# A change to a kernel

A Trainium2 kernel in raw Bass. Each change is traced through the code before it is run; then its result is given, and at the end why.

## The inputs

From the reference program:

~~~python
D_MODEL = 2048
BATCH = 1
SEQ = 256
DEPTH = 1
S5_GROUP_CH = 16
S5_STATE = 64
S5_WIDTH = D_MODEL
S5_GROUPS = S5_WIDTH // S5_GROUP_CH
DT_MIN = 1e-3
DT_MAX = 1e-1
DN_QK_HEADS = 16
DN_V_HEADS = 32
DN_HEAD_DIM = 128
DN_KEY_WIDTH = DN_QK_HEADS * DN_HEAD_DIM
DN_VALUE_WIDTH = DN_V_HEADS * DN_HEAD_DIM
DN_CONV_CH = 2 * DN_KEY_WIDTH + DN_VALUE_WIDTH
DN_CONV = 4
DN_CHUNK = 64
N_EXPERTS = 32
TOP_K = 4
D_EXPERT = 512
SWIGLU_LIMIT = 7.0
SWIGLU_ALPHA = 1.702
MOE_BLOCK = 128
DEEPNORM_ALPHA = (2 * DEPTH) ** 0.25
DEEPNORM_BETA = (8 * DEPTH) ** -0.25
LN_EPS = 1e-5
RMS_EPS = 1e-6
L2_EPS = 1e-6
S5_MAX_REAL = -1e-4
OFF_S5 = 0
OFF_QKV = OFF_S5 + S5_WIDTH
OFF_Z = OFF_QKV + DN_CONV_CH
OFF_BETA = OFF_Z + DN_VALUE_WIDTH
OFF_DECAY = OFF_BETA + DN_V_HEADS
OFF_GATE_S5 = OFF_DECAY + DN_V_HEADS
OFF_GATE_DN = OFF_GATE_S5 + D_MODEL
IN_COLS = OFF_GATE_DN + D_MODEL
kernel_name = 'hybrid_s5_gdn_moe_deepnorm'
~~~

The reference program's inputs, by name, type and shape:

~~~text
x: float32 [1, 256, 2048]
w_in: float32 [1, 2048, 18496]
dn_conv_w: float32 [1, 8192, 4]
dn_a_log: float32 [1, 32]
dn_dt_bias: float32 [1, 32]
dn_norm_w: float32 [1, 128]
w_dn_out: float32 [1, 4096, 2048]
s5_lam_re: float32 [1, 128, 64]
s5_lam_im: float32 [1, 128, 64]
s5_log_dt: float32 [1, 128]
s5_b_re: float32 [1, 128, 64, 16]
s5_b_im: float32 [1, 128, 64, 16]
s5_c_re: float32 [1, 128, 16, 64]
s5_c_im: float32 [1, 128, 16, 64]
s5_d: float32 [1, 128, 16]
w_glu_a: float32 [1, 2048, 2048]
w_glu_b: float32 [1, 2048, 2048]
w_mix_out: float32 [1, 2048, 2048]
ln1_g: float32 [1, 2048]
ln1_b: float32 [1, 2048]
w_router: float32 [1, 2048, 32]
b_router: float32 [1, 32]
w_gate: float32 [1, 32, 2048, 512]
b_gate: float32 [1, 32, 512]
w_up: float32 [1, 32, 2048, 512]
b_up: float32 [1, 32, 512]
w_down: float32 [1, 32, 512, 2048]
b_down: float32 [1, 32, 2048]
ln2_g: float32 [1, 2048]
ln2_b: float32 [1, 2048]
~~~

## The kernel

This version passes the check below. Parts that the changes do not touch are left out, as marked.

~~~python
import math
from contextlib import ExitStack
import concourse.bass as bass
from concourse import mybir
ALU = mybir.AluOpType
ACT = mybir.ActivationFunctionType
F32 = mybir.dt.float32
I32 = mybir.dt.int32
AX_X = mybir.AxisListType.X
P = 128
T = 256
MT = T // P
D = 2048
KD = D // P
SC = 256
RING = 3
H_V, H_QK = 32, 16
GROUPS = 8
GV, GQ = H_V // GROUPS, H_QK // GROUPS
LEVELS = 7
OFF_Q = 2048
OFF_K = OFF_Q + H_QK * P
OFF_V = OFF_K + H_QK * P
OFF_Z = OFF_V + H_V * P
OFF_BD = OFF_Z + H_V * P
OFF_GS5 = OFF_BD + 2 * H_V
OFF_GDN = OFF_GS5 + D
STEPS = 64
NCH = T // STEPS
NJ = 64
N_E, TOP_K, F_E = 32, 4, 512
KF = F_E // P
ALPHA = 2.0 ** 0.25
LIMIT, SW_ALPHA = 7.0, 1.702
LN_EPS, RMS_EPS, L2_EPS = 1e-5, 1e-6, 1e-6
TWO_PI = 2.0 * math.pi
TWO_PI_HI = 6.28125
TWO_PI_LO = TWO_PI - TWO_PI_HI
PI_SAFE = 3.1415925
S_GROUP = 0
S_U = S_GROUP + 6 * GROUPS
S_DN = S_U + 8
S_GLU = S_DN + 24
S_MIX = S_GLU + 24
U_USE = 2 * GROUPS
DN_USE = U_USE + 3
GLU_USE = DN_USE + 8
GS5_USE = U_USE + 2
MIX_USE = (GLU_USE + 8, GLU_USE + 8, GS5_USE + 8)
def build(nc, x, w_in, conv_w, a_log, dt_bias, norm_w, w_dn, lam_re, lam_im, log_dt, b_re, b_im, c_re, c_im,
          d_skip, w_glu_a, w_glu_b, w_mix, ln1_g, ln1_b, w_router, b_router, w_gate, b_gate, w_up, b_up,
          w_down, b_down, ln2_g, ln2_b, out):
    ds = bass.ds
    with ExitStack() as ctx:
        def sb(name, shape, dt=F32):
            return ctx.enter_context(nc.sbuf_tensor(name, shape, dt))
        def sem(name):
            return ctx.enter_context(nc.semaphore(name))
        ps = [ctx.enter_context(nc.psum_tensor(f"bank{i}", [P, 512], F32)) for i in range(8)]
        ident = sb("ident", [P, P])
        masks = sb("masks", [P, 8 * P])
        upper = masks[:, 0:P]
        ones = sb("ones", [P, P])
# ... lines 64 to 84 left out
        ARENA = 51000
        arena = sb("arena", [P, ARENA])
        def at(off, *dims):
            n = 1
            for d in dims:
                n *= d
            assert off + n <= ARENA, (off, dims)
            v = arena[:, off:off + n]
            if len(dims) == 1:
                return v
            names = "abcde"[:len(dims)]
            return v.rearrange(f"p ({' '.join(names)}) -> p {' '.join(names)}",
                               **{names[i]: dims[i] for i in range(1, len(dims))})
        ring = at(0, RING, KD, SC)
        XT = 12288
        xT = at(XT, KD, T)
        OT = 16384
        oT = at(OT, H_V, T)
        SH = 24576
# ... lines 104 to 116 left out
        R = at(SH + 7936, GV, P)
# ... lines 118 to 131 left out
        SS = at(SS0, STEPS + 1, 2, NJ)
        BT0 = SS0 + (STEPS + 1) * 2 * NJ
        BT = at(BT0, 2, KD, P)
        CT = at(BT0 + 4096, 2, KD, P)
        MG = BT0 + 8192
        mg = at(MG, KD, T)
        TM = MG + 4096
        Arr = at(TM, 2, NJ)
        Aim = at(TM + 128, 2, NJ)
        m1 = at(TM + 256, 2, NJ)
        m2 = at(TM + 384, 2, NJ)
# ... lines 143 to 154 left out
        h1 = at(SH, MT, D)
        acc = at(SH + 4096, MT, D)
        lnrow = at(XT, 2, D)
        h1T = at(XT, KD, T)
        GW = at(SH + 8192, KD, F_E)
        UW = at(SH + 16384, KD, F_E)
        DW = at(OT, KF, D)
# ... lines 162 to 166 left out
        brow = at(6144, 2, F_E)
        wr = at(7168, KD, N_E)
        ln2row = at(8192, 2, D)
        rt = at(TM, 8, MT, N_E)
        wt = rt[:, 0]
        rm = sb("rm", [P, 8, MT])
        wtT = at(TM + 512, T)[0:N_E]
        const_ready = sem("const_ready")
        load_free, scan_begun = sem("load_free"), sem("scan_begun")
        pro_loaded = sem("pro_loaded")
        slot_loaded = [sem(f"slot{i}_loaded") for i in range(RING)]
        bank_ready = [sem(f"bank{i}_ready") for i in range(3)]
        bank_taken = [sem(f"bank{i}_taken") for i in range(3)]
        xt_ready, xt_taken = sem("xt_ready"), sem("xt_taken")
        bd_ready, glog_ready, gcum_ready, prologue_done = (sem("bd_ready"), sem("glog_ready"), sem("gcum_ready"),
                                                           sem("prologue_done"))
        sp_in, sp_done, kd_in, kd_out = sem("sp_in"), sem("sp_done"), sem("kd_in"), sem("kd_out")
        s5_dve, s5_act, ln_act, rev_ready = sem("s5_dve"), sem("s5_act"), sem("ln_act"), sem("rev_ready")
# ... lines 185 to 198 left out
        s5_loaded, s5_tr, s5_trc, s5_step = sem("s5_loaded"), sem("s5_tr"), sem("s5_trc"), sem("s5_step")
        uch_ready = sem("uch_ready")
        bu_ready, bu_taken, chunk_filled, scan_done = (sem("bu_ready"), sem("bu_taken"), sem("chunk_filled"),
                                                       sem("scan_done"))
        y_ready, y_taken, gd_ready, merged_ready = sem("y_ready"), sem("y_taken"), sem("gd_ready"), sem("merged_ready")
        gelu_done = sem("gelu_done")
        glu_ready, glu_used = sem("glu_ready"), sem("glu_used")
        x_loaded, ln_loaded, ln_step = sem("x_loaded"), sem("ln_loaded"), sem("ln_step")
        h1_ready, ht_ready, ht_taken, logit_ready, wt_ready, wtt_ready, wtt_taken = (
            sem("h1_ready"), sem("ht_ready"), sem("ht_taken"), sem("logit_ready"), sem("wt_ready"),
            sem("wtt_ready"), sem("wtt_taken"))
        rt_loaded, rexp_in, rexp_out = sem("rt_loaded"), sem("rexp_in"), sem("rexp_out")
        bd2_ready, acc0_ready = sem("bd2_ready"), sem("acc0_ready")
        gw_loaded, uw_loaded, dw_loaded, brow_loaded = (sem("gw_loaded"), sem("uw_loaded"), sem("dw_loaded"),
                                                        sem("brow_loaded"))
        gate_done, gate_taken, up_done, up_taken = sem("gate_done"), sem("gate_taken"), sem("up_done"), sem("up_taken")
        sig_ready, hb_ready = sem("sig_ready"), sem("hb_ready")
        htr_ready, htr_taken = sem("htr_ready"), sem("htr_taken")
        dn_ready = [sem(f"down_bank{i}_ready") for i in range(2)]
        dn_taken = [sem(f"down_bank{i}_taken") for i in range(2)]
        ln2_loaded, out_ready, out_done = sem("ln2_loaded"), sem("out_ready"), sem("out_done")
        def in_rows(w):
            return w.rearrange("(p k) n -> p k n", k=KD)
        def tile_rows(w):
            return w.rearrange("(k p) n -> p k n", p=P)
        block = ctx.enter_context(nc.Block())
        @block.sync
        def _(sp):
# ... lines 227 to 231 left out
            sp.dma_start(normw, norm_w.rearrange("(p o) -> p o", o=1)).then_inc(pro_loaded, 16)
            def load_slot(buf, src, bank, taken):
                sp.wait_ge(bank_taken[bank], taken)
                sp.sem_inc(load_free, 1)
                sp.dma_start(ring[:, buf], src).then_inc(slot_loaded[buf], 16)
# ... lines 237 to 248 left out
            for c, cc in enumerate((c_re, c_im)):
                sp.dma_start(craw[:, c], cc.rearrange("(k a) q n -> (a q) k n", k=KD)).then_inc(s5_loaded, 16)
            sp.dma_start(dsk, d_skip.rearrange("(k a) q -> (a q) k", k=KD), allow_slow_non_contiguous=True).then_inc(s5_loaded, 16)
            with sp.Fori(0, 2) as q:
                for r in range(3):
# ... lines 254 to 266 left out
            sp.wait_ge(phase_done[2], 4)
            sp.dma_start(h1, x[0].rearrange("(m p) d -> p m d", p=P)).then_inc(x_loaded, 16)
            sp.dma_start(lnrow[:, 0], ln1_g.partition_broadcast(P)).then_inc(ln_loaded, 16)
            sp.dma_start(lnrow[:, 1], ln1_b.partition_broadcast(P)).then_inc(ln_loaded, 16)
            for r in range(1, 2):
                load_slot((S_MIX + r) % RING, tile_rows(w_mix[:, SC * r:SC * r + SC]), r, MIX_USE[r] + 1)
            with sp.Fori(0, 2) as q:
                for r in range(2, 5):
                    load_slot((S_MIX + r) % RING, tile_rows(w_mix[:, ds(768 * q + SC * r, SC)]), r % 3,
                              MIX_USE[r % 3] + r // 3 + 1 + q)
            def load_gate(e):
                sp.dma_start(GW.rearrange("p k n -> p (k n)"),
                             w_gate[ds(e, 1)].rearrange("o (p k) n -> p (o k n)", k=KD)).then_inc(gw_loaded, 16)
            def load_up(e):
                sp.dma_start(brow[:, 0], b_gate[ds(e, 1)].rearrange("o n -> (o n)").partition_broadcast(P)).then_inc(brow_loaded, 16)
                sp.dma_start(brow[:, 1], b_up[ds(e, 1)].rearrange("o n -> (o n)").partition_broadcast(P)).then_inc(brow_loaded, 16)
                sp.dma_start(UW.rearrange("p k n -> p (k n)"),
                             w_up[ds(e, 1)].rearrange("o (p k) n -> p (o k n)", k=KD)).then_inc(uw_loaded, 16)
            def load_down(e):
                sp.dma_start(DW.rearrange("p k n -> p (k n)"),
                             w_down[ds(e, 1)].rearrange("o (p k) n -> p (o k n)", k=KF)).then_inc(dw_loaded, 16)
            load_gate(0)
            sp.wait_ge(phase_done[3], 4)
            sp.dma_start(wr, w_router.rearrange("(p k) e -> p k e", k=KD)).then_inc(rt_loaded, 16)
            sp.dma_start(rt[:, 7, 0], b_router.partition_broadcast(P)).then_inc(rt_loaded, 16)
            sp.dma_start(rt[:, 7, 1], b_router.partition_broadcast(P)).then_inc(rt_loaded, 16)
            sp.dma_start(bdn[0:N_E, :], b_down).then_inc(rt_loaded, 16)
            load_up(0)
            sp.dma_start(ln2row[:, 0], ln2_g.partition_broadcast(P)).then_inc(ln2_loaded, 16)
            sp.dma_start(ln2row[:, 1], ln2_b.partition_broadcast(P)).then_inc(ln2_loaded, 16)
            with sp.Fori(0, N_E - 1) as e:
                sp.wait_ge(gate_done, e + 1)
                sp.sem_inc(load_free, 1)
                load_gate(e + 1)
                sp.wait_ge(dn_taken[1], 4 * e + 1)
                sp.sem_inc(load_free, 1)
                load_down(e)
                sp.wait_ge(up_taken, 2 * e + 2)
                sp.sem_inc(load_free, 1)
                load_up(e + 1)
            sp.wait_ge(dn_taken[1], 4 * N_E - 3)
            load_down(N_E - 1)
            for m in range(MT):
                sp.wait_ge(out_ready, m + 1)
                sp.dma_start(out[0, m * P:m * P + P, :], h1[:, m]).then_inc(out_done, 16)
            sp.wait_ge(out_done, 32)
        @block.gpsimd
        def _(pool):
# ... lines 315 to 349 left out
            pool.drain()
            g.tensor_scalar(halfmask[:, 0:1], halfmask[:, 1:2], -1.0, 1.0, ALU.mult, ALU.add).then_inc(const_ready, 1)
            with pool.Fori(0, GROUPS) as gi:
                for c in range(2):
# ... lines 354 to 374 left out
                g.tensor_tensor(qd.rearrange("p (b r) d -> p b r d", r=2),
                                qkT[:, 0, :, P:T].unsqueeze(2).to_broadcast([P, GQ, 2, P]),
                                Eg.rearrange("p (b r) d -> p b r d", r=2), ALU.mult)
                pool.drain()
                pool.sem_inc(aux_ready, 1)
            pool.sem_inc(phase_done[0], 1)
            pool.wait_ge(s5_step, 4)
            g.memset(SS[:, 0], 0.0)
            pool.drain()
            with pool.Fori(0, NCH) as ch:
                pool.wait_ge(chunk_filled, ch + 1)
                pool.sem_inc(scan_begun, 1)
                with pool.Fori(0, STEPS) as t:
                    prev = SS[:, ds(t, 1)].rearrange("p o c j -> p (o c) j")
                    cur = SS[:, ds(t + 1, 1)].rearrange("p o c j -> p (o c) j")
                    g.tensor_tensor(m1, Arr, prev, ALU.mult)
                    g.tensor_tensor(m2[:, 0], Aim[:, 0], SS[:, ds(t, 1), 1].rearrange("p o j -> p (o j)"), ALU.mult)
                    g.tensor_tensor(m2[:, 1], Aim[:, 1], SS[:, ds(t, 1), 0].rearrange("p o j -> p (o j)"), ALU.mult)
                    pool.drain()
                    g.tensor_tensor(m1, m1, m2, ALU.add)
                    pool.drain()
                    g.tensor_tensor(cur, cur, m1, ALU.add)
                    pool.drain()
                g.tensor_copy(SS[:, 0], SS[:, STEPS])
                pool.drain()
                pool.sem_inc(scan_done, 1)
            for i in (1, 2, 3):
                pool.sem_inc(phase_done[i], 1)
            pool.wait_ge(phase_done[2], 4)
            g.iota(rt[:, 4], pattern=[[0, MT], [-1, N_E]], base=N_E, channel_multiplier=0,
                   allow_small_or_imprecise_dtypes=True).then_inc(rev_ready, 1)
        @block.tensor
        def _(pe):
            mm, tr = nc.tensor.matmul, nc.tensor.transpose
            pe.wait_ge(pro_loaded, 96)
            pe.wait_ge(const_ready, 1)
            for i in range(8):
# ... lines 412 to 423 left out
            mm(ps[0][:, 0:64], upper, gl2, start=True, stop=True)
            mm(ps[0][:, 64:96], ones[:, :], glog[:, 0], start=True, stop=True).then_inc(gcum_ready, 1)
            pe.wait_ge(prologue_done, 1)
            def project(arrived, buf, bank, use, rhs):
                pe.wait_ge(slot_loaded[buf], arrived)
                pe.wait_ge(bank_taken[bank], use + 1)
                for ct in range(2):
                    for k in range(KD):
                        last = mm(ps[bank][:, ct * T:ct * T + T], ring[:, buf, k, ct * P:ct * P + P], rhs[:, k, :],
                                  start=k == 0, stop=k == KD - 1)
                last.then_inc(bank_ready[bank], 1)
            with pe.Fori(0, GROUPS) as g:
                for r in range(4):
# ... lines 437 to 452 left out
                for c in range(2):
                    pe.wait_ge(gu_ready, 2 * g + c + 1)
                    mm(ps[3 + 2 * c][:, :], ones[:, :], gU[:, c].rearrange("p a t -> p (a t)"),
                       start=True, stop=True).then_inc(gb_ready, 1)
                    for i in range(2):
                        for b in range(GQ):
# ... lines 459 to 510 left out
            def u_slot(s_div, r, use):
                project(16 * (s_div + 1), (S_U + r) % RING, r % 3, use, xT)
# ... lines 513 to 535 left out
            with pe.Fori(0, NCH) as ch:
# ... lines 537 to 547 left out
                for h in range(2):
                    project(16 * ((S_DN // RING + 1) + 2 * ch + h), S_DN % RING, 0, DN_USE + 2 * ch + h, xT)
                    pe.wait_ge(bank_taken[1], DN_USE + 2 * ch + h + 1)
                    for half in range(2):
                        buf = (S_DN + 1 + half) % RING
                        pe.wait_ge(slot_loaded[buf], 16 * ((S_DN + 1 + half) // RING + 1 + 2 * ch + h))
                        for ct in range(2):
                            for k in range(KD):
# ... lines 556 to 558 left out
                    last.then_inc(bank_ready[1], 1)
                pe.wait_ge(scan_done, ch + 1)
                pe.wait_ge(y_taken, ch + 1)
                for k in range(KD):
                    for i in range(4):
# ... lines 564 to 576 left out
            def mix_slot(s16, r, use):
                buf, bank = (S_MIX + r) % RING, 3 + r % 3
                pe.wait_ge(slot_loaded[buf], s16)
                pe.wait_ge(bank_taken[r % 3], use)
                for m in range(MT):
                    for k in range(KD):
                        last = mm(ps[bank][:, m * SC:m * SC + SC], mg[:, k, m * P:m * P + P], ring[:, buf, k, :],
                                  start=k == 0, stop=k == KD - 1)
                last.then_inc(bank_ready[r % 3], 1)
# ... lines 586 to 609 left out
            for m in range(MT):
                for n in range(4):
                    last = mm(ps[(2 + 4 * m + n) % 8][:, :], wtT[:, m * P:m * P + P], bdn[0:N_E, n * 512:n * 512 + 512],
                              start=True, stop=True)
            last.then_inc(bd2_ready, 1)
            pe.wait_ge(acc0_ready, 1)
            def gate(e):
                pe.wait_ge(gw_loaded, 16 * e + 16)
                pe.wait_ge(gate_taken, e + 1)
                for m in range(MT):
                    for k in range(KD):
                        last = mm(ps[m][:, :], h1T[:, k, m * P:m * P + P], GW[:, k, :], start=k == 0, stop=k == KD - 1)
                last.then_inc(gate_done, 1)
            def up(e):
                pe.wait_ge(uw_loaded, 16 * e + 16)
                for m in range(MT):
                    for k in range(KD):
                        last = mm(ps[2 + m][:, :], h1T[:, k, m * P:m * P + P], UW[:, k, :],
                                  start=k == 0, stop=k == KD - 1)
                last.then_inc(up_done, 1)
            def down(e):
                pe.wait_ge(hb_ready, e + 1)
                for m in range(MT):
                    for k in range(KF):
                        last = tr(ps[4 + m][:, k * P:k * P + P], hb[:, m, k::KF], ident[:, :])
                last.then_inc(htr_ready, 1)
                pe.wait_ge(htr_taken, e + 1)
                pe.wait_ge(dw_loaded, 16 * e + 16)
                for n in range(8):
                    pe.wait_ge(dn_taken[n % 2], 4 * e + n // 2 + 1)
                    for k in range(KF):
                        last = mm(ps[6 + n % 2][:, :], hT[:, k, (n // 4) * P:(n // 4) * P + P],
                                  DW[:, k, (n % 4) * 512:(n % 4) * 512 + 512], start=k == 0, stop=k == KF - 1)
                    last.then_inc(dn_ready[n % 2], 1)
            gate(0)
            up(0)
            with pe.Fori(1, N_E) as e:
                gate(e)
                down(e - 1)
                up(e)
            down(N_E - 1)
        @block.scalar
        def _(act):
            A = nc.scalar.activation
            for i in range(0, 8, 2):
                act.wait_ge(xt_ready, i + 1)
                nc.scalar.copy(xT[:, 2 * i:2 * i + 2, :], ps[i][:, :].rearrange("p (k t) -> p k t", k=2)).then_inc(xt_taken, 1)
            act.wait_ge(bd_ready, 1)
            bd = ps[0][:, 0:128].rearrange("p (m c) -> p m c", m=2)
# ... lines 659 to 671 left out
            with act.Fori(0, GROUPS) as g:
# ... lines 673 to 684 left out
                A(rn[:, 0:512], rn[:, 0:512], ACT.Exp, scale=-0.5, bias=lnq)
                A(rn[:, 512:1024], rn[:, 512:1024], ACT.Exp, scale=-0.5).then_inc(rn_ready, 1)
                act.wait_ge(tok_ready, g + 1)
                for c in range(2):
# ... lines 689 to 699 left out
                act.wait_ge(apply_pe, 6 * g + 2)
                nc.scalar.copy(Sst, ps[4][:, :].rearrange("p (a d) -> p a d", a=GV)).then_inc(apply_act, 1)
                act.wait_ge(apply_pe, 6 * g + 3)
                nc.scalar.copy(oT[:, ds(GV * g, GV), 0:P], ps[7][:, :].rearrange("p (a t) -> p a t", a=GV)).then_inc(apply_act, 1)
                act.wait_ge(apply_pe, 6 * g + 6)
                nc.scalar.copy(oT[:, ds(GV * g, GV), P:T], ps[6][:, :].rearrange("p (a t) -> p a t", a=GV)).then_inc(apply_act, 1)
                act.drain()
                A(sq.rearrange("p (a t) -> p a t", a=GV), oT[:, ds(GV * g, GV), :], ACT.Square).then_inc(osq_ready, 1)
# ... lines 708 to 710 left out
                act.drain()
                A(rn, rn, ACT.Exp, scale=-0.5).then_inc(orn_ready, 1)
            act.sem_inc(phase_done[0], 1)
            act.wait_ge(phase_done[0], 4)
            def take_u(bank, use, k):
                act.wait_ge(bank_ready[bank], use + 1)
                nc.scalar.copy(uT[:, k, :], ps[bank][:, :].rearrange("p (k t) -> p k t", k=2)).then_inc(bank_taken[bank], 1)
# ... lines 718 to 732 left out
            for n in range(0, 16):
# ... lines 734 to 736 left out
                if n >= 12:
                    A(dst, src, ACT.Copy, scale=-1.0).then_inc(s5_trc, 1)
                else:
                    nc.scalar.copy(dst, src).then_inc(s5_trc, 1)
            act.sem_inc(bu_taken, 1)
            view = SS[:, 1:STEPS + 1].rearrange("p t c (h k i) -> p h c i k t", h=2, i=4)
            with act.Fori(0, NCH) as ch:
                for c in range(2):
                    for kh in range(2):
                        act.wait_ge(bu_ready, 4 * ch + 2 * c + kh + 1)
                        for i in range(4):
                            nc.scalar.copy(view[:, kh, c, i], ps[4 + i][:, :].rearrange("p (k t) -> p k t", k=8))
# ... lines 749 to 751 left out
                for h in range(2):
                    act.wait_ge(bank_ready[0], DN_USE + 1 + 2 * ch + h)
                    act.wait_ge(merged_ready, 2 * ch + h + 1)
                    A(gdt, ps[0][:, :], ACT.Sigmoid)
                    act.drain()
                    act.sem_inc(bank_taken[0], 1)
                    act.sem_inc(gd_ready, 1)
            act.sem_inc(phase_done[1], 1)
            act.wait_ge(y_taken, NCH + 1)
            for i in range(4):
                last = A(uT[:, 4 * i:4 * i + 4], uT[:, 4 * i:4 * i + 4], ACT.Gelu_apprx_tanh)
            act.drain()
            act.sem_inc(gelu_done, 1)
            with act.Fori(0, 8) as c:
                act.wait_ge(glu_used, c + 1)
                act.wait_ge(bank_ready[1], GLU_USE + c + 1)
                A(ta, ps[1][:, :], ACT.Sigmoid).then_inc(bank_taken[1], 1)
                act.wait_ge(bank_ready[2], GS5_USE + 1 + c)
                A(tb, ps[2][:, :], ACT.Sigmoid).then_inc(bank_taken[2], 1)
                act.drain()
                act.sem_inc(glu_ready, 1)
# ... lines 773 to 782 left out
            for i in range(0, 8, 2):
                act.wait_ge(ht_ready, i + 1)
                nc.scalar.copy(h1T[:, 2 * i:2 * i + 2, :], ps[i][:, :].rearrange("p (k t) -> p k t", k=2)).then_inc(ht_taken, 1)
            for r in range(TOP_K):
                act.wait_ge(rexp_in, r + 1)
                A(rm[:, 4 + r], rm[:, 4 + r], ACT.Exp).then_inc(rexp_out, 1)
            def hidden(e):
                act.wait_ge(gate_taken, e + 2)
                A(sg, gb, ACT.Sigmoid, scale=SW_ALPHA).then_inc(sig_ready, 1)
            def turn(e):
                act.wait_ge(htr_ready, e + 1)
                for m in range(MT):
                    last = nc.scalar.copy(hT[:, :, m * P:m * P + P], ps[4 + m][:, :].rearrange("p (k t) -> p k t", k=KF))
                last.then_inc(htr_taken, 1)
            hidden(0)
            with act.Fori(1, N_E) as e:
                hidden(e)
                turn(e - 1)
            turn(N_E - 1)
            for m in range(MT):
                act.wait_ge(ln_step, MT + m + 1)
                v = stats[:, 50:51]
                A(v, v, ACT.Ln, bias=eps_ln)
                act.drain()
                A(v, v, ACT.Exp, scale=-0.5)
# ... lines 808 to 810 left out
        def _(dve):
            V = nc.vector
# ... lines 813 to 897 left out
                def by_head(v, width):
                    return v.unsqueeze(2).to_broadcast([P, GV, width])
# ... lines 900 to 993 left out
            for c in range(2):
                for g2 in range(2):
                    V.tensor_scalar(cwide[:, c, :, g2, :], craw[:, c], halfmask[:, g2:g2 + 1], None, ALU.mult)
            dve.drain()
            dve.sem_inc(s5_step, 1)
            dve.wait_ge(s5_trc, 16)
            dve.sem_inc(s5_step, 1)
            dve.sem_inc(y_taken, 1)
            dve.sem_inc(merged_ready, 1)
            with dve.Fori(0, NCH) as ch:
                V.tensor_copy(uch, uT[:, :, ds(STEPS * ch, STEPS)]).then_inc(uch_ready, 1)
                for h in range(2):
                    dve.wait_ge(bank_ready[1], DN_USE + 1 + 2 * ch + h)
                    dve.wait_ge(gd_ready, 2 * ch + h + 1)
                    V.tensor_tensor(mg[:, ds(4 * ch + 2 * h, 2), :], ps[1][:, :].rearrange("p (k t) -> p k t", k=2),
                                    gdt.rearrange("p (k t) -> p k t", k=2), ALU.mult)
                    dve.drain()
                    dve.sem_inc(bank_taken[1], 1)
                    dve.sem_inc(merged_ready, 1)
                dve.wait_ge(y_ready, ch + 1)
                for kh in range(2):
                    uv = uT[:, kh * 8:kh * 8 + 8, ds(STEPS * ch, STEPS)]
# ... lines 1016 to 1037 left out
            def take_mix(r, use, cols):
                dve.wait_ge(bank_ready[r % 3], use)
                hv = h1[:, :, cols]
                V.scalar_tensor_tensor(out=hv, in0=hv, scalar=ALPHA, in1=ps[3 + r % 3][:, :].rearrange("p (m n) -> p m n", m=2),
                                       op0=ALU.mult, op1=ALU.add)
                dve.drain()
                dve.sem_inc(bank_taken[r % 3], 1)
# ... lines 1045 to 1069 left out
                dve.wait_ge(ht_ready, i + 1)
                V.tensor_copy(h1T[:, 2 * i:2 * i + 2, :], ps[i][:, :].rearrange("p (k t) -> p k t", k=2)).then_inc(ht_taken, 1)
            lg, eq, oh, rev = rt[:, 1], rt[:, 2], rt[:, 3], rt[:, 4]
            dve.wait_ge(rt_loaded, 64)
            dve.wait_ge(logit_ready, 1)
            V.tensor_tensor(lg, ps[0][:, 0:MT * N_E].rearrange("p (m e) -> p m e", m=MT), rt[:, 7], ALU.add)
            V.memset(wt, 0.0)
            dve.wait_ge(rev_ready, 1)
            dve.drain()
            def wide(v):
                return v.unsqueeze(2).to_broadcast([P, MT, N_E])
            for r in range(TOP_K):
                V.tensor_reduce(rm[:, r], lg, AX_X, ALU.max)
                dve.drain()
# ... lines 1084 to 1088 left out
                dve.drain()
                V.tensor_reduce(rt[:, 5, :, 0:1].rearrange("p m o -> p (m o)"), eq, AX_X, ALU.max)
                dve.drain()
                V.tensor_tensor(oh, eq, rt[:, 5, :, 0:1].to_broadcast([P, MT, N_E]), ALU.is_equal)
                dve.drain()
                V.scalar_tensor_tensor(out=lg, in0=oh, scalar=-3.0e38, in1=lg, op0=ALU.mult, op1=ALU.add)
                dve.wait_ge(rexp_out, r + 1)
                V.tensor_tensor(oh, oh, wide(rm[:, 4 + r]), ALU.mult)
                dve.drain()
                V.tensor_tensor(wt, wt, oh, ALU.add)
                dve.drain()
            V.tensor_reduce(rm[:, 0], wt, AX_X, ALU.add)
            dve.drain()
            V.reciprocal(rm[:, 1], rm[:, 0])
# ... lines 1103 to 1106 left out
            dve.wait_ge(wtt_ready, 1)
            V.tensor_copy(wtT[:, :], ps[1][0:N_E, 0:T]).then_inc(wtt_taken, 1)
            dve.wait_ge(bd2_ready, 1)
            for m in range(MT):
                for n in range(4):
                    V.tensor_copy(acc[:, m, n * 512:n * 512 + 512], ps[(2 + 4 * m + n) % 8][:, :])
            dve.drain()
            dve.sem_inc(acc0_ready, 1)
            dve.sem_inc(gate_taken, 1)
            for b in range(2):
                dve.sem_inc(dn_taken[b], 1)
            def take_gate(e):
                dve.wait_ge(gate_done, e + 1)
                dve.wait_ge(brow_loaded, 32 * e + 32)
                for m in range(MT):
                    V.tensor_tensor(gb[:, m], ps[m][:, :], brow[:, 0], ALU.add)
                dve.drain()
                V.tensor_scalar(gb, gb, LIMIT, None, ALU.min)
                dve.drain()
                dve.sem_inc(gate_taken, 1)
            def take_up(e):
                dve.wait_ge(up_done, e + 1)
                for m in range(MT):
                    V.tensor_tensor(hb[:, m], ps[2 + m][:, :], brow[:, 1], ALU.add)
                dve.drain()
                dve.sem_inc(up_taken, 2)
                V.tensor_scalar(hb, hb, LIMIT, -LIMIT, ALU.min, ALU.max)
                dve.drain()
                V.scalar_tensor_tensor(out=hb, in0=hb, scalar=1.0, in1=gb, op0=ALU.add, op1=ALU.mult)
                dve.drain()
                dve.wait_ge(sig_ready, e + 1)
                for m in range(MT):
                    wcol = wt[:, m, ds(e, 1)] if not isinstance(e, int) else wt[:, m, e:e + 1]
                    V.scalar_tensor_tensor(out=hb[:, m], in0=hb[:, m], scalar=wcol, in1=sg[:, m],
                                           op0=ALU.mult, op1=ALU.mult)
                dve.drain()
                dve.sem_inc(hb_ready, 1)
            def add_down(e):
                for n in range(8):
                    av = acc[:, n // 4, (n % 4) * 512:(n % 4) * 512 + 512]
                    dve.wait_ge(dn_ready[n % 2], 4 * e + n // 2 + 1)
                    V.tensor_tensor(av, av, ps[6 + n % 2][:, :], ALU.add).then_inc(dn_taken[n % 2], 1)
            take_gate(0)
            take_up(0)
            with dve.Fori(1, N_E) as e:
                take_gate(e)
                add_down(e - 1)
                take_up(e)
            add_down(N_E - 1)
            dve.wait_ge(ln2_loaded, 32)
            dve.drain()
            for m in range(MT):
                V.scalar_tensor_tensor(out=h1[:, m], in0=h1[:, m], scalar=ALPHA, in1=acc[:, m], op0=ALU.mult, op1=ALU.add)
                dve.drain()
                norm(m, ln2row, MT + m)
                dve.sem_inc(out_ready, 1)
_INS = ['x', 'w_in', 'dn_conv_w', 'dn_a_log', 'dn_dt_bias', 'dn_norm_w', 'w_dn_out', 's5_lam_re', 's5_lam_im',
# ... lines 1164 to 1166 left out
def kernel(**inputs):
# ... lines 1168 to 1173 left out
    for name in _INS:
        a = _np.ascontiguousarray(inputs[name])
        arrays[f"in_{name}_dram"] = a
        ap = nc.dram_tensor(f"in_{name}_dram", a.shape, _mybir.dt.from_np(a.dtype), kind="ExternalInput").ap()
        args.append(ap if name == 'x' else ap[0])
    o = nc.dram_tensor("out_0_dram", (1, T, D), F32, kind="ExternalOutput").ap()
# ... lines 1180 to 1183 left out
~~~

## The check

Each version is built for the chip and then run in the instruction-level simulator with its race detector on. The run must end, and the outputs must be finite and agree with the reference within bounds. A version can fail by a data race, a semaphore race, a deadlock, NaN or inf, wrong values, a read of memory that it has not written, or a refusal by the build. The simulator fills memory that was never written with NaN and refuses most reads of bytes that still belong to an earlier tile. The race detector takes semaphore waits and drains, with what follows from them, as order. Queue order serves between TensorE's matmuls and transposes, except in the row-tile case below; on another engine it does not order a compute instruction's write after an earlier compute instruction's read, whatever the distance. It also counts as data races, when nothing orders them, two engines on one PSUM bank and 32-partition quadrant, reads included; two matmuls from different row tiles of one tiling mode into one bank and quadrant; and two Pool instructions in which different Q7 cores both read or both write the same 16 partitions, the cores being counted from each operand's start partition. A wait on an engine's compute instruction covers its earlier compute instructions. Most reads of SBUF or PSUM bytes last written under another tensor's name are refused, padding included.

## Change 1, to the kernel above

~~~diff
--- before.py
+++ after.py
@@ -31,6 +31,7 @@
 N_E, TOP_K, F_E = 32, 4, 512
 KF = F_E // P
 ALPHA = 2.0 ** 0.25
+CAP = 64
 LIMIT, SW_ALPHA = 7.0, 1.702
 LN_EPS, RMS_EPS, L2_EPS = 1e-5, 1e-6, 1e-6
 TWO_PI = 2.0 * math.pi
@@ -171,7 +172,19 @@
         wt = rt[:, 0]
         rm = sb("rm", [P, 8, MT])
         wtT = at(TM + 512, T)[0:N_E]
+        xg = at(2048, KD, CAP)
+        sgb = at(3072, F_E)
+        ssg = at(3584, F_E)
+        shb = at(4096, F_E)
+        shT = at(4608, KF, CAP)
+        pwT = at(4864, T)
+        ysb = at(0, D)
+        Psel = at(TM + 768, MT, CAP)
+        Pw = at(TM + 768 + MT * CAP, MT, CAP)
+        slots1 = at(TM + 768 + 2 * MT * CAP, CAP)
+        flag = sb("flag", [P, 1], I32)
         const_ready = sem("const_ready")
+        turn_begun = sem("turn_begun")
         load_free, scan_begun = sem("load_free"), sem("scan_begun")
         pro_loaded = sem("pro_loaded")
         slot_loaded = [sem(f"slot{i}_loaded") for i in range(RING)]
@@ -203,6 +216,11 @@
         y_ready, y_taken, gd_ready, merged_ready = sem("y_ready"), sem("y_taken"), sem("gd_ready"), sem("merged_ready")
         gelu_done = sem("gelu_done")
         glu_ready, glu_used = sem("glu_ready"), sem("glu_used")
+        sel_ready, pos_ready, flag_ready, upper_ready = (sem("sel_ready"), sem("pos_ready"), sem("flag_ready"),
+                                                         sem("upper_ready"))
+        p_built, xg_done, xg_taken, y_copied, sc_done, sc_taken, sdn_done = (
+            sem("p_built"), sem("xg_done"), sem("xg_taken"), sem("y_copied"), sem("sc_done"), sem("sc_taken"),
+            sem("sdn_done"))
         x_loaded, ln_loaded, ln_step = sem("x_loaded"), sem("ln_loaded"), sem("ln_step")
         h1_ready, ht_ready, ht_taken, logit_ready, wt_ready, wtt_ready, wtt_taken = (
             sem("h1_ready"), sem("ht_ready"), sem("ht_taken"), sem("logit_ready"), sem("wt_ready"),
@@ -294,18 +312,34 @@
             load_up(0)
             sp.dma_start(ln2row[:, 0], ln2_g.partition_broadcast(P)).then_inc(ln2_loaded, 16)
             sp.dma_start(ln2row[:, 1], ln2_b.partition_broadcast(P)).then_inc(ln2_loaded, 16)
-            with sp.Fori(0, N_E - 1) as e:
-                sp.wait_ge(gate_done, e + 1)
-                sp.sem_inc(load_free, 1)
-                load_gate(e + 1)
-                sp.wait_ge(dn_taken[1], 4 * e + 1)
-                sp.sem_inc(load_free, 1)
-                load_down(e)
-                sp.wait_ge(up_taken, 2 * e + 2)
-                sp.sem_inc(load_free, 1)
-                load_up(e + 1)
-            sp.wait_ge(dn_taken[1], 4 * N_E - 3)
-            load_down(N_E - 1)
+            sp.wait_ge(flag_ready, 1)
+            over = sp.value_load(flag[0:1, 0:1], min_val=0, max_val=1)
+            with sp.If(over < 1):
+                with sp.Fori(0, N_E - 1) as e:
+                    sp.wait_ge(gate_done, e + 1)
+                    sp.sem_inc(load_free, 1)
+                    load_gate(e + 1)
+                    sp.wait_ge(y_copied, 4 * e + 2)
+                    sp.sem_inc(load_free, 1)
+                    load_down(e)
+                    sp.wait_ge(up_taken, 2 * e + 2)
+                    sp.sem_inc(load_free, 1)
+                    load_up(e + 1)
+                sp.wait_ge(y_copied, 4 * N_E - 2)
+                load_down(N_E - 1)
+            with sp.If(over > 0):
+                with sp.Fori(0, N_E - 1) as e:
+                    sp.wait_ge(gate_done, e + 1)
+                    sp.sem_inc(load_free, 1)
+                    load_gate(e + 1)
+                    sp.wait_ge(dn_taken[1], 4 * e + 1)
+                    sp.sem_inc(load_free, 1)
+                    load_down(e)
+                    sp.wait_ge(up_taken, 2 * e + 2)
+                    sp.sem_inc(load_free, 1)
+                    load_up(e + 1)
+                sp.wait_ge(dn_taken[1], 4 * N_E - 3)
+                load_down(N_E - 1)
             for m in range(MT):
                 sp.wait_ge(out_ready, m + 1)
                 sp.dma_start(out[0, m * P:m * P + P, :], h1[:, m]).then_inc(out_done, 16)
@@ -378,31 +412,18 @@
                 pool.drain()
                 pool.sem_inc(aux_ready, 1)
             pool.sem_inc(phase_done[0], 1)
-            pool.wait_ge(s5_step, 4)
-            g.memset(SS[:, 0], 0.0)
-            pool.drain()
-            with pool.Fori(0, NCH) as ch:
-                pool.wait_ge(chunk_filled, ch + 1)
-                pool.sem_inc(scan_begun, 1)
-                with pool.Fori(0, STEPS) as t:
-                    prev = SS[:, ds(t, 1)].rearrange("p o c j -> p (o c) j")
-                    cur = SS[:, ds(t + 1, 1)].rearrange("p o c j -> p (o c) j")
-                    g.tensor_tensor(m1, Arr, prev, ALU.mult)
-                    g.tensor_tensor(m2[:, 0], Aim[:, 0], SS[:, ds(t, 1), 1].rearrange("p o j -> p (o j)"), ALU.mult)
-                    g.tensor_tensor(m2[:, 1], Aim[:, 1], SS[:, ds(t, 1), 0].rearrange("p o j -> p (o j)"), ALU.mult)
-                    pool.drain()
-                    g.tensor_tensor(m1, m1, m2, ALU.add)
-                    pool.drain()
-                    g.tensor_tensor(cur, cur, m1, ALU.add)
-                    pool.drain()
-                g.tensor_copy(SS[:, 0], SS[:, STEPS])
-                pool.drain()
-                pool.sem_inc(scan_done, 1)
             for i in (1, 2, 3):
                 pool.sem_inc(phase_done[i], 1)
             pool.wait_ge(phase_done[2], 4)
             g.iota(rt[:, 4], pattern=[[0, MT], [-1, N_E]], base=N_E, channel_multiplier=0,
-                   allow_small_or_imprecise_dtypes=True).then_inc(rev_ready, 1)
+                   allow_small_or_imprecise_dtypes=True)
+            g.iota(slots1, pattern=[[1, CAP]], base=1, channel_multiplier=0, allow_small_or_imprecise_dtypes=True)
+            g.memset(upper, 1.0)
+            pool.drain()
+            g.affine_select(out=upper, in_=upper, compare_op=ALU.is_ge, fill=0.0, base=0,
+                            pattern=[[1, P]], channel_multiplier=-1)
+            pool.drain()
+            pool.sem_inc(rev_ready, 1)
         @block.tensor
         def _(pe):
             mm, tr = nc.tensor.matmul, nc.tensor.transpose
@@ -613,6 +634,12 @@
                               start=True, stop=True)
             last.then_inc(bd2_ready, 1)
             pe.wait_ge(acc0_ready, 1)
+            sel = rt[:, 6]
+            mm(ps[2][:, 0:N_E], upper, sel[:, 0], start=True, stop=True)
+            mm(ps[2][:, N_E:2 * N_E], ones[:, :], sel[:, 0], start=True, stop=False)
+            mm(ps[2][:, N_E:2 * N_E], upper, sel[:, 1], start=False, stop=True)
+            mm(ps[2][:, 2 * N_E:3 * N_E], ones[:, :], sel[:, 0], start=True, stop=False)
+            mm(ps[2][:, 2 * N_E:3 * N_E], ones[:, :], sel[:, 1], start=False, stop=True).then_inc(pos_ready, 1)
             def gate(e):
                 pe.wait_ge(gw_loaded, 16 * e + 16)
                 pe.wait_ge(gate_taken, e + 1)
@@ -641,13 +668,76 @@
                         last = mm(ps[6 + n % 2][:, :], hT[:, k, (n // 4) * P:(n // 4) * P + P],
                                   DW[:, k, (n % 4) * 512:(n % 4) * 512 + 512], start=k == 0, stop=k == KF - 1)
                     last.then_inc(dn_ready[n % 2], 1)
-            gate(0)
-            up(0)
-            with pe.Fori(1, N_E) as e:
-                gate(e)
-                down(e - 1)
-                up(e)
-            down(N_E - 1)
+            def gather(e):
+                pe.wait_ge(p_built, e + 1)
+                if not isinstance(e, int):
+                    pe.wait_ge(sc_taken, 8 * e - 6)
+                for i in range(2):
+                    for k in range(8):
+                        for m in range(MT):
+                            last = mm(ps[i][:, k * CAP:k * CAP + CAP], h1[:, m, 8 * i + k::KD], Psel[:, m],
+                                      start=m == 0, stop=m == MT - 1)
+                    last.then_inc(xg_done, 1)
+            def expand(bank, w, loaded, e, done):
+                pe.wait_ge(loaded, 16 * e + 16)
+                for k in range(KD):
+                    last = mm(ps[bank][0:CAP, :], xg[:, k, :], w[:, k, :], start=k == 0, stop=k == KD - 1)
+                last.then_inc(done, 1)
+            def sgate(e):
+                pe.wait_ge(xg_taken, 2 * e + 2)
+                pe.wait_ge(gate_taken, e + 1)
+                expand(2, GW, gw_loaded, e, gate_done)
+            def sturn(e):
+                pe.wait_ge(hb_ready, e + 1)
+                pe.sem_inc(turn_begun, 1)
+                for m in range(MT):
+                    tr(ps[4][0:CAP, 256 + m * P:256 + m * P + P], Pw[:, m], ident[:, :])
+                for k in range(KF):
+                    last = tr(ps[4][:, k * CAP:k * CAP + CAP], shb[0:CAP, k::KF], ident[0:CAP, 0:CAP])
+                last.then_inc(htr_ready, 1)
+            def sdown(e):
+                pe.wait_ge(htr_taken, e + 1)
+                pe.wait_ge(dw_loaded, 16 * e + 16)
+                pe.wait_ge(sc_taken, 8 * e + 4)
+                for n in range(4):
+                    pe.wait_ge(y_copied, 4 * e + n + 1)
+                    for k in range(KF):
+                        last = mm(ps[5 + n % 2][0:CAP, :], shT[:, k, :], DW[:, k, n * 512:n * 512 + 512],
+                                  start=k == 0, stop=k == KF - 1)
+                    last.then_inc(sdn_done, 1)
+            def scatter(e):
+                pe.wait_ge(y_copied, 4 * e + 6)
+                for n in range(8):
+                    pe.wait_ge(sc_taken, 8 * e + n + 1)
+                    last = mm(ps[(0, 1, 6, 7)[n % 4]][:, :], pwT[0:CAP, (n // 4) * P:(n // 4) * P + P],
+                              ysb[0:CAP, (n % 4) * 512:(n % 4) * 512 + 512], start=True, stop=True)
+                    last.then_inc(sc_done, 1)
+            def sparse(e):
+                gather(e)
+                sturn(e - 1)
+                sgate(e)
+                sdown(e - 1)
+                expand(3, UW, uw_loaded, e, up_done)
+                scatter(e - 1)
+            pe.wait_ge(flag_ready, 1)
+            over = pe.value_load(flag[0:1, 0:1], min_val=0, max_val=1)
+            with pe.If(over < 1):
+                gather(0)
+                sgate(0)
+                expand(3, UW, uw_loaded, 0, up_done)
+                with pe.Fori(1, N_E) as e:
+                    sparse(e)
+                sturn(N_E - 1)
+                sdown(N_E - 1)
+                scatter(N_E - 1)
+            with pe.If(over > 0):
+                gate(0)
+                up(0)
+                with pe.Fori(1, N_E) as e:
+                    gate(e)
+                    down(e - 1)
+                    up(e)
+                down(N_E - 1)
         @block.scalar
         def _(act):
             A = nc.scalar.activation
@@ -794,11 +884,40 @@
                 for m in range(MT):
                     last = nc.scalar.copy(hT[:, :, m * P:m * P + P], ps[4 + m][:, :].rearrange("p (k t) -> p k t", k=KF))
                 last.then_inc(htr_taken, 1)
-            hidden(0)
-            with act.Fori(1, N_E) as e:
-                hidden(e)
-                turn(e - 1)
-            turn(N_E - 1)
+            def sgather(e):
+                for i in range(2):
+                    act.wait_ge(xg_done, 2 * e + i + 1)
+                    nc.scalar.copy(xg[:, 8 * i:8 * i + 8, :], ps[i][:, :].rearrange("p (k t) -> p k t", k=8)).then_inc(xg_taken, 1)
+            def shidden(e):
+                act.wait_ge(gate_taken, e + 2)
+                A(ssg[0:CAP], sgb[0:CAP], ACT.Sigmoid, scale=SW_ALPHA).then_inc(sig_ready, 1)
+            def sturn(e):
+                act.wait_ge(htr_ready, e + 1)
+                nc.scalar.copy(shT, ps[4][:, 0:KF * CAP].rearrange("p (k t) -> p k t", k=KF))
+                nc.scalar.copy(pwT[0:CAP], ps[4][0:CAP, 256:512]).then_inc(htr_taken, 1)
+            def sdown(e):
+                for n in range(4):
+                    act.wait_ge(sdn_done, 4 * e + n + 1)
+                    nc.scalar.copy(ysb[0:CAP, n * 512:n * 512 + 512], ps[5 + n % 2][0:CAP, :]).then_inc(y_copied, 1)
+            act.wait_ge(flag_ready, 1)
+            over = act.value_load(flag[0:1, 0:1], min_val=0, max_val=1)
+            with act.If(over < 1):
+                act.sem_inc(y_copied, 2)
+                sgather(0)
+                shidden(0)
+                with act.Fori(1, N_E) as e:
+                    sgather(e)
+                    sturn(e - 1)
+                    shidden(e)
+                    sdown(e - 1)
+                sturn(N_E - 1)
+                sdown(N_E - 1)
+            with act.If(over > 0):
+                hidden(0)
+                with act.Fori(1, N_E) as e:
+                    hidden(e)
+                    turn(e - 1)
+                turn(N_E - 1)
             for m in range(MT):
                 act.wait_ge(ln_step, MT + m + 1)
                 v = stats[:, 50:51]
@@ -997,12 +1116,30 @@
             dve.drain()
             dve.sem_inc(s5_step, 1)
             dve.wait_ge(s5_trc, 16)
-            dve.sem_inc(s5_step, 1)
+            V.memset(SS[:, 0], 0.0)
+            dve.drain()
             dve.sem_inc(y_taken, 1)
             dve.sem_inc(merged_ready, 1)
             with dve.Fori(0, NCH) as ch:
                 V.tensor_copy(uch, uT[:, :, ds(STEPS * ch, STEPS)]).then_inc(uch_ready, 1)
+                dve.wait_ge(chunk_filled, ch + 1)
+                dve.sem_inc(scan_begun, 1)
                 for h in range(2):
+                    with dve.Fori(h * STEPS // 2, (h + 1) * STEPS // 2) as t:
+                        prev = SS[:, ds(t, 1)].rearrange("p o c j -> p (o c) j")
+                        cur = SS[:, ds(t + 1, 1)].rearrange("p o c j -> p (o c) j")
+                        V.tensor_tensor(m1, Arr, prev, ALU.mult)
+                        V.tensor_tensor(m2[:, 0], Aim[:, 0], SS[:, ds(t, 1), 1].rearrange("p o j -> p (o j)"), ALU.mult)
+                        V.tensor_tensor(m2[:, 1], Aim[:, 1], SS[:, ds(t, 1), 0].rearrange("p o j -> p (o j)"), ALU.mult)
+                        dve.drain()
+                        V.tensor_tensor(cur, cur, m1, ALU.add)
+                        dve.drain()
+                        V.tensor_tensor(cur, cur, m2, ALU.add)
+                        dve.drain()
+                    if h == 1:
+                        V.tensor_copy(SS[:, 0], SS[:, STEPS])
+                        dve.drain()
+                        dve.sem_inc(scan_done, 1)
                     dve.wait_ge(bank_ready[1], DN_USE + 1 + 2 * ch + h)
                     dve.wait_ge(gd_ready, 2 * ch + h + 1)
                     V.tensor_tensor(mg[:, ds(4 * ch + 2 * h, 2), :], ps[1][:, :].rearrange("p (k t) -> p k t", k=2),
@@ -1073,7 +1210,9 @@
             dve.wait_ge(rt_loaded, 64)
             dve.wait_ge(logit_ready, 1)
             V.tensor_tensor(lg, ps[0][:, 0:MT * N_E].rearrange("p (m e) -> p m e", m=MT), rt[:, 7], ALU.add)
+            sel = rt[:, 6]
             V.memset(wt, 0.0)
+            V.memset(sel, 0.0)
             dve.wait_ge(rev_ready, 1)
             dve.drain()
             def wide(v):
@@ -1092,7 +1231,9 @@
                 V.tensor_tensor(oh, eq, rt[:, 5, :, 0:1].to_broadcast([P, MT, N_E]), ALU.is_equal)
                 dve.drain()
                 V.scalar_tensor_tensor(out=lg, in0=oh, scalar=-3.0e38, in1=lg, op0=ALU.mult, op1=ALU.add)
+                V.tensor_tensor(sel, sel, oh, ALU.add)
                 dve.wait_ge(rexp_out, r + 1)
+                dve.drain()
                 V.tensor_tensor(oh, oh, wide(rm[:, 4 + r]), ALU.mult)
                 dve.drain()
                 V.tensor_tensor(wt, wt, oh, ALU.add)
@@ -1112,6 +1253,14 @@
                     V.tensor_copy(acc[:, m, n * 512:n * 512 + 512], ps[(2 + 4 * m + n) % 8][:, :])
             dve.drain()
             dve.sem_inc(acc0_ready, 1)
+            pos = rt[:, 5]
+            dve.wait_ge(pos_ready, 1)
+            V.tensor_copy(pos, ps[2][:, 0:MT * N_E].rearrange("p (m e) -> p m e", m=MT))
+            V.tensor_reduce(rm[:, 0, 0:1], ps[2][:, 2 * N_E:3 * N_E], AX_X, ALU.max)
+            dve.drain()
+            V.tensor_scalar(flag[:, :], rm[:, 0, 0:1], CAP + 0.5, None, ALU.is_gt)
+            dve.drain()
+            dve.sem_inc(flag_ready, 1)
             dve.sem_inc(gate_taken, 1)
             for b in range(2):
                 dve.sem_inc(dn_taken[b], 1)
@@ -1146,13 +1295,66 @@
                     av = acc[:, n // 4, (n % 4) * 512:(n % 4) * 512 + 512]
                     dve.wait_ge(dn_ready[n % 2], 4 * e + n // 2 + 1)
                     V.tensor_tensor(av, av, ps[6 + n % 2][:, :], ALU.add).then_inc(dn_taken[n % 2], 1)
-            take_gate(0)
-            take_up(0)
-            with dve.Fori(1, N_E) as e:
-                take_gate(e)
-                add_down(e - 1)
-                take_up(e)
-            add_down(N_E - 1)
+            def column(v, m, e):
+                return v[:, m, e:e + 1] if isinstance(e, int) else v[:, m, ds(e, 1)]
+            def select(e):
+                for m in range(MT):
+                    V.tensor_scalar(Psel[:, m], slots1, column(pos, m, e), column(sel, m, e), ALU.is_equal, ALU.mult)
+                dve.drain()
+                dve.sem_inc(p_built, 1)
+            def stake_gate(e):
+                dve.wait_ge(gate_done, e + 1)
+                dve.wait_ge(brow_loaded, 32 * e + 32)
+                V.tensor_tensor(sgb[0:CAP], ps[2][0:CAP, :], brow[0:CAP, 0], ALU.add)
+                dve.drain()
+                V.tensor_scalar(sgb[0:CAP], sgb[0:CAP], LIMIT, None, ALU.min)
+                dve.drain()
+                dve.sem_inc(gate_taken, 1)
+            def stake_up(e):
+                dve.wait_ge(up_done, e + 1)
+                V.tensor_tensor(shb[0:CAP], ps[3][0:CAP, :], brow[0:CAP, 1], ALU.add)
+                for m in range(MT):
+                    V.tensor_scalar(Pw[:, m], slots1, column(pos, m, e), column(wt, m, e), ALU.is_equal, ALU.mult)
+                dve.drain()
+                dve.sem_inc(up_taken, 2)
+                V.tensor_scalar(shb[0:CAP], shb[0:CAP], LIMIT, -LIMIT, ALU.min, ALU.max)
+                dve.drain()
+                V.scalar_tensor_tensor(out=shb[0:CAP], in0=shb[0:CAP], scalar=1.0, in1=sgb[0:CAP],
+                                       op0=ALU.add, op1=ALU.mult)
+                dve.drain()
+                dve.wait_ge(sig_ready, e + 1)
+                V.tensor_tensor(shb[0:CAP], shb[0:CAP], ssg[0:CAP], ALU.mult)
+                dve.drain()
+                dve.sem_inc(hb_ready, 1)
+            def add_scatter(e):
+                for n in range(8):
+                    av = acc[:, n // 4, (n % 4) * 512:(n % 4) * 512 + 512]
+                    dve.wait_ge(sc_done, 8 * e + n + 1)
+                    V.tensor_tensor(av, av, ps[(0, 1, 6, 7)[n % 4]][:, :], ALU.add).then_inc(sc_taken, 1)
+            over = dve.value_load(flag[0:1, 0:1], min_val=0, max_val=1)
+            with dve.If(over < 1):
+                dve.sem_inc(sc_taken, 4)
+                select(0)
+                stake_gate(0)
+                select(1)
+                stake_up(0)
+                with dve.Fori(1, N_E - 1) as e:
+                    stake_gate(e)
+                    select(e + 1)
+                    stake_up(e)
+                    add_scatter(e - 1)
+                stake_gate(N_E - 1)
+                stake_up(N_E - 1)
+                add_scatter(N_E - 2)
+                add_scatter(N_E - 1)
+            with dve.If(over > 0):
+                take_gate(0)
+                take_up(0)
+                with dve.Fori(1, N_E) as e:
+                    take_gate(e)
+                    add_down(e - 1)
+                    take_up(e)
+                add_down(N_E - 1)
             dve.wait_ge(ln2_loaded, 32)
             dve.drain()
             for m in range(MT):
~~~

### Trace

1. Hunks, in order.
 - Constant `CAP = 64`.
 - Arena views `ysb` 0–2047, `xg` 2048–3071, `sgb` 3072, `ssg` 3584, `shb` 4096, `shT` 4608, `pwT` 4864–5119. `Psel`, `Pw`, `slots1` sit at TM+768 to TM+1087, with a separate `flag` (I32).
 - New semaphores.
 - SP: `value_load` of `flag`, and two exclusive load loops.
 - Pool: the scan is removed; `slots1` is filled and `upper` rebuilt before `rev_ready`.
 - PE: position matmuls in bank 2, then gather/expand/turn/down/scatter in banks 0–7.
 - ACT: copies out of banks 0, 1, 4, 5, 6, and `y_copied` raised by 2.
 - DVE: the scan with `m1`, `m2`, `SS`; `sel` (`rt[:, 6]`), `pos` (`rt[:, 5]`), `flag`; the sparse stages.

2. Scan: which waits left with Pool? `s5_step >= 4` and `chunk_filled`. DVE now runs `V.memset(SS[:, 0], 0.0)` after `s5_trc >= 16`, the condition behind the removed increment, and repeats the `chunk_filled` wait. `s5_step` now stops one lower; a waiter for 4 in an omitted line cannot be ruled out, but the only printed one was Pool's. `prev` is read in the first group, `cur` gets `m1`, drain, `cur` gets `m2`, drain. Rewriting `m1` or `m2` at t+1 follows those drains. Trips run 0–31, then 32–63; the copy of column 64 is drained before `scan_done`.

3. Can the interleaved scan deadlock? For ch=0, h=0 DVE needs `bank_ready[1]` and `gd_ready` 1. ACT gives the latter after the fills, using the initial `merged_ready` of 1. For h=1 DVE scans on its own, raises `scan_done`, then waits for the projection that PE issues before its own `scan_done` wait. No cycle. `scan_begun` has no printed waiter.

4. Pool's early `phase_done` increments: each of 1–3 still needs the three other engines to reach 4. `upper` is rewritten after `phase_done[2] >= 4`, with drains around the in-place select. The select keeps 1 where i−p ≥ 0, so `upper[j,i]` is 1 for j ≤ i. As stationary operand it gives an inclusive count. PE reads it after `acc0_ready`, which follows DVE's `rev_ready` wait. Any later use of `masks` is in omitted lines.

5. Router: `sel` is zeroed and drained, then adds `oh`; the new drain precedes the in-place `oh` multiply. Does another omitted line use `rt[:, 6]`? No printed line does. Bank 2 is free at the position matmuls, since `acc0_ready` follows the acc copies. Groups there run one after another on disjoint columns, so a later `start` clears bits only of finished sums. Tile 1 gets the total of tile 0 plus its own prefix; columns 64–95 hold totals, identical on every partition. `flag` is 0 or 1, drained before `flag_ready`. Every engine that branches waits for it, and DVE has its own drain.

6. New low views lie over former ring slots and the dense scratch. `bdn`'s place is omitted; if `shb` covers it, `bd2_ready` precedes every sparse write. `brow` at 6144, `wr` and `ln2row` lie above 5119. All are views of the one tensor `arena`. Whether phase 3 still holds data under `slots1` is in omitted lines.

7. Layout. `h1[:, m, 8*i+k::KD]` gives features 16p+8i+k, matching GW's `(p k)` rows. Eight 64-wide outputs fill 512 columns of a bank. `shb[0:CAP, k::KF]` matches DW's rows. Pw turned is [64, 256]; scatter contracts K=64 to 128×512. Empty slots have zero `Psel` and `Pw` columns, and biases give finite rows. The weight moves from `hb` into `Pw`, the same product. Both pointer scalars are fp32, one dtype as the Trainium skill's VectorE page asks. GpSimd touches no PSUM.

8. First trips. `gather(0)` needs `p_built` 1; ACT raises `xg_taken` to 2; `sgate(0)` needs `gate_taken` 1; up goes to bank 3. DVE `select(1)` overwrites `Psel` only after `gate_done` 1, which covers gather(0). In e=1, gather needs `sc_taken >= 2`; it starts at 4. `sturn(0)` needs `hb_ready` 1, which needs `sig_ready` 1 from ACT after `gate_taken` 2: available. `sgate(1)` needs `xg_taken` 4 and `gate_taken` 2: fine. ACT's order sgather(1), sturn(0), shidden(1), sdown(0) matches PE's.

9. `sdown(e)`: `y_copied` starts at 2+4e. For n=2 it waits 4e+3, so copy 0 has left bank 5; n=3 likewise bank 6. Bank 6 is shared with scatter n=2, 6, and `sc_taken >= 8e+4` means every earlier add is done. Scatter waits `4e+6`, all four copies. At n=4 it waits 8e+5, so add 0 has left bank 0. Before n=0 bank 0 holds gather(e+1), which `xg_taken` has seen copied. gather(e) waits 8e−6 = 4+8(e−2)+6, i.e. add n=5 of scatter(e−2), the last on bank 1.

10. Could PE stall at scatter(0) n=4, as DVE adds only after `stake_up(1)`? That needs `up_done` 2, issued before scatter, and `sig_ready` 2 from shidden(1), before ACT's sdown(0). It proceeds. Bank 3 has no direct wait in `expand`: `uw_loaded` 16e+16 comes from `load_up(e)`, issued after `up_taken >= 2e`, after DVE's drained read. Bank 4 is held by `htr_taken`.

11. SBUF reuse: `xg` is rewritten after `xg_done`, behind both expands on PE. `pwT` and `shT` are rewritten after `htr_ready`, behind the previous scatter and down. `ysb` after `sdn_done`, behind the previous scatter. `Pw` and `shb` after `up_done`, behind `sturn(e-1)`. `sgb` after the earlier `sig_ready`; `ssg` after `gate_taken`, behind the earlier drained multiply. DW is reloaded at `y_copied >= 4e+2`, all copies of e−1.

12. Last trips: DVE's loop ends at e=30 having selected 31. gather(31) needs 242, met by add_scatter(29). SP's final load waits 126 = 2+124. `add_scatter(N_E - 2)` and `add_scatter(N_E - 1)` adjoin without a drain on the same `acc` slices: a race? sdown(31) waits `sc_taken >= 252`, every add of 30, and `sc_done` of 31 follows on PE, so the chain orders them.

13. Row tiles: K=128 and K=64 operands all start at partition 0, so no two row tiles of one mode meet in a bank. The final `h1` update follows PE's gathers through `sc_done`. The dense branch keeps its old waits.

14. Nothing printed fails. The riskiest access is `gather` into banks 0 and 1, shared with scatter, closed by `pe.wait_ge(sc_taken, 8 * e - 6)`. Residual doubt lies in omitted lines: `s5_step` waiters, `rt[:, 6]`, and scratch near TM+768. A pass is the forecast.

Verdict before the run: it passes the check (chance of passing: 82 in 100).

### Result

The version passed the check.

## Why change 1 passed

A near version failed with a data race:

~~~text
RaceCondition: Single-core race (core 0)
READ(arena) without proper synchronization with prior op WRITE(arena) which is DVE instruction #860, but this READ is only synchronized with DVE instructions through #859.
Prior Instruction I-3736 : DVE TensorTensor out=[dt.float32@arena_set+49536:[[51000, 128], [1, 128]]] in=[dt.float32@arena_set+49280:[[51000, 128], [1, 128]], dt.float32@arena_set:R[DVE_tmp_3743][[51000, 128], [1, 128]]] op=AluOpType.mult 
[cut]
~~~

From that version to this one:

~~~diff
--- before.py
+++ after.py
@@ -185,4 +185,5 @@
         flag = sb("flag", [P, 1], I32)
         const_ready = sem("const_ready")
+        turn_begun = sem("turn_begun")
         load_free, scan_begun = sem("load_free"), sem("scan_begun")
         pro_loaded = sem("pro_loaded")
@@ -689,8 +690,9 @@
             def sturn(e):
                 pe.wait_ge(hb_ready, e + 1)
+                pe.sem_inc(turn_begun, 1)
+                for m in range(MT):
+                    tr(ps[4][0:CAP, 256 + m * P:256 + m * P + P], Pw[:, m], ident[:, :])
                 for k in range(KF):
-                    tr(ps[4][:, k * CAP:k * CAP + CAP], shb[0:CAP, k::KF], ident[0:CAP, 0:CAP])
-                for m in range(MT):
-                    last = tr(ps[4][0:CAP, 256 + m * P:256 + m * P + P], Pw[:, m], ident[:, :])
+                    last = tr(ps[4][:, k * CAP:k * CAP + CAP], shb[0:CAP, k::KF], ident[0:CAP, 0:CAP])
                 last.then_inc(htr_ready, 1)
             def sdown(e):
@@ -1130,4 +1132,5 @@
                         V.tensor_tensor(m2[:, 0], Aim[:, 0], SS[:, ds(t, 1), 1].rearrange("p o j -> p (o j)"), ALU.mult)
                         V.tensor_tensor(m2[:, 1], Aim[:, 1], SS[:, ds(t, 1), 0].rearrange("p o j -> p (o j)"), ALU.mult)
+                        dve.drain()
                         V.tensor_tensor(cur, cur, m1, ALU.add)
                         dve.drain()
~~~

The weakest place is the scan now on VectorE: `V.tensor_tensor(m1, Arr, prev, ALU.mult)` writes `m1`, and `V.tensor_tensor(cur, cur, m1, ALU.add)` reads it on the same engine. The `dve.drain()` between the `m2` products and that addition orders the two. The next drains order `cur`, `m2` and the following trip.

The near version lacked this drain. The operands of its message fit `m1`: 128 wide, output 256 elements above the input, as `m1` at `TM + 256` is above `Arr` at `TM`, with a register-addressed second input like `prev`. `m2[:, 0]` lies as far above `Aim[:, 0]` but is 64 wide. The reader is cut, so it is likely the addition of `m1`.

The rule comes from the check's text and the message: waits and drains give order, VectorE queue order does not. The Trainium skill's VectorE page agrees that a same-engine read after a write needs more than program order, though it measured one intervening VectorE op as removing the stale read; here two `m2` products intervene. The near version on a chip: not run.

The sparse stages hold by the counts rechecked, such as 242 at `gather(31)` and 252 at `sdown(31)`.

The trace in hindsight. The forecast was right. Steps 8 to 12 decided it with the slot and bank counts; recounted, 8e−6 is six adds of e−2, 126 is 2+124, and 242 and 252 hold. Step 2 is thin at the decisive spot: it says "`prev` is read in the first group, `cur` gets `m1`, drain" and never names the drain before that addition, the line whose absence failed the near version. Steps 2 to 6 and 14 leaned on left-out lines; the pass settles for the simulator the doubts about other `s5_step` waiters, `rt[:, 6]` and the scratch near TM+768.

To carry over. When a recurrence moves to VectorE, check for each product and sum that a drain or wait stands between the write of a scratch tile and its read on the same engine, even where other instructions lie between.
